# A change to a kernel

A Trainium2 kernel in raw Bass. Each change is traced through the code before it is run; then its result is given, and at the end why.

## The inputs

From the reference program:

~~~python
D_MODEL = 1024
BATCH = 1
SEQ = 256
DEPTH = 2
N_A = DEPTH // 2
N_B = DEPTH - N_A
N_META = 16
POOL_WINDOWS = (2, 4, 8, 16)
N_POOL_GROUPS = len(POOL_WINDOWS)
POOL_GROUP_DIM = D_MODEL // N_POOL_GROUPS
MAX_WINDOW = max(POOL_WINDOWS)
N_HEADS = 8
QK_NOPE_DIM = 128
QK_ROPE_DIM = 64
V_HEAD_DIM = 128
Q_LORA_RANK = 384
KV_LORA_RANK = 256
ROPE_THETA = 10000.0
ATTN_SCALE = (QK_NOPE_DIM + QK_ROPE_DIM) ** -0.5
Q_BLOCK = 128
N_EXPERT_GROUPS = 4
EXPERTS_PER_GROUP = 8
N_EXPERTS = N_EXPERT_GROUPS * EXPERTS_PER_GROUP
TOP_K_IN_GROUP = 2
D_EXPERT = 256
MOE_GROUP_ROWS = 256
RMS_EPS = 1e-6
NEG_INF = -1e30
D_FF = 2816
NORM_EPS = 1e-6
NSA_HEADS = 8
NSA_KV_HEADS = 2
NSA_GROUP = NSA_HEADS // NSA_KV_HEADS
NSA_HEAD_DIM = 64
CMP_BLOCK = 32
CMP_STRIDE = 16
SEL_BLOCK = 64
SEL_TOPK = 16
WINDOW = 512
FORCE_SCORE = 1e4
SSD_HEADS = 16
SSD_HEAD_DIM = 64
SSD_D_INNER = SSD_HEADS * SSD_HEAD_DIM
SSD_GROUPS = 2
SSD_STATE = 128
SSD_CONV = 4
SSD_CHUNK = 128
SSD_NORM_EPS = 1e-5
def setup_inputs(seed=0):
    out = dict(first_inputs(seed))
    for name, value in second_inputs(seed + 1).items():
        if name != "x":
            out[name + "_2"] = value
    return out
def setup_inputs(seed=0):
    import zlib
    import numpy as np
    out = dict(_drawn_inputs(seed))
    spreads = {}
    factors = {'b_q_norm': 3.362,
     'router_g_bias': 3.202,
     'a_cmp_pe_k_2': 191.128,
     'a_cmp_pe_v_2': 8.0,
     'c_w1_2': 8.0,
     'c_w2_2': 8.0,
     'c_ln_b_2': 5.739,
     'c_k_k_2': 7.438}
    for name, (base, spread) in spreads.items():
        noise = np.random.default_rng([zlib.crc32(name.encode()), seed]).standard_normal(out[name].shape)
        drawn = base * np.exp(spread * noise) if base else spread * noise
        out[name] = __import__('jax').numpy.asarray(drawn.astype(out[name].dtype))
    for name, factor in factors.items():
        out[name] = (out[name] * factor).astype(out[name].dtype)
    return out
~~~

## The kernel

This version passes the check below. Parts that the changes do not touch are left out, as marked.

~~~python
import math
from contextlib import ExitStack
import numpy as np
import concourse.bass as bass
from concourse import mybir
F32 = mybir.dt.float32
F32R = mybir.dt.float32r
ALU = mybir.AluOpType
ACT = mybir.ActivationFunctionType
AX = mybir.AxisListType.X
P = 128
D = 1024
KT = D // P
SEQ = 256
# ... lines 15 to 23 left out
ROPE = 64
V_DIM = 128
# ... lines 26 to 28 left out
N_GROUPS = 4
PER_GROUP = 8
# ... lines 31 to 33 left out
CAP = 32
# ... lines 35 to 38 left out
HD = 64
# ... lines 40 to 51 left out
RC = 32
# ... lines 53 to 58 left out
C_ID, C_ONE, C_CAUSAL, C_TRI, C_ROT, C_HEAD = 0, 128, 256, 384, 512, 640
# ... lines 60 to 62 left out
C_IOTA = C_RWK + 2 * RC
C_HSEL = C_IOTA + 8
# ... lines 65 to 70 left out
def constants():
# ... lines 72 to 83 left out
    inv = (np.float32(10000.0) ** (-np.arange(0, ROPE, 2, dtype=np.float32) / np.float32(ROPE))).astype(np.float32)
# ... lines 85 to 109 left out
SLOTS = 10
UNIT = 2048
# ... lines 112 to 259 left out
    def at(self, n):
        return self.sem, self.base + n
    def one(self):
        self.given += 1
        return self.sem, 1
# ... lines 265 to 269 left out
class Stream:
    def __init__(self, nc, ins):
        self.nc = nc
        with nc.sbuf_tensor("w_rounded", [P, SLOTS, UNIT], F32R) as self.rounded:
# ... lines 274 to 276 left out
        self.units, at = [], {}
# ... lines 278 to 291 left out
        self.slot, self.before, self.turn = [], [], []
# ... lines 293 to 324 left out
        more = ctx.enter_context(self.nc.sbuf_tensor(label, [P, n, UNIT], F32, side="right"))
# ... lines 326 to 344 left out
class Core:
    def __init__(self, nc, ins):
# ... lines 347 to 351 left out
        with nc.sbuf_tensor("rs", [P, 2, L1], F32) as self.rs:
            pass
        self.spread = nc.alloc_sbuf_tensor("spread", [P, 2, L1], F32R)
# ... lines 355 to 357 left out
        self.ps = nc.alloc_psum_tensor("ps", [P, 8, 512], F32)
# ... lines 359 to 363 left out
    def sig(self, name):
        if name not in self.signals:
            self.signals[name] = self.spare.pop() if self.spare else Signal(self.nc, name)
        return self.signals[name].begin()
    def retire(self, *names):
        for name in names:
            self.spare.append(self.signals.pop(name))
# ... lines 371 to 375 left out
    def con(self, at, n=P):
        return self.cst[:, at:at + n]
    def col(self, name, i=0, n=1):
        at = VEC_AT[name] + i
# ... lines 380 to 386 left out
        self.name, self.x, self.store, self.T, self.token_tiles, self.by, self.after, self.onto = name, x, store, T, tiles, by, after, onto
# ... lines 388 to 396 left out
        self.K, self.group = K, group
        self.loads = [(g, b) for g in group for b in range(len(g.loads))]
    def run(self, before, banks=8):
        K, nc, S = self.K, self.K.nc, self.K.stream
# ... lines 401 to 403 left out
        tiles = []
# ... lines 405 to 466 left out
def pool_mixer(K):
    nc, I, S = K.nc, K.ins, K.stream
    gt = KT // POOL_G
    band_unit, w_unit = S.take("pool_band"), S.take("pool_w")
    with ExitStack() as ctx:
# ... lines 472 to 484 left out
        eps_set, squared_a, squared_v, rooted, inverse = (K.sig(n) for n in ("eps_set", "squared", "squared_v", "rooted", "inverse"))
# ... lines 486 to 532 left out
        def _(act):
# ... lines 534 to 540 left out
            nc.scalar.activation(st[:, 1], st[:, 0], ACT.Sqrt, bias=eps, scale=1.0 / D).then_inc(*rooted.one())
# ... lines 542 to 553 left out
        def _(dve):
# ... lines 555 to 562 left out
            dve.wait_ge(*rooted.at(1))
            nc.vector.reciprocal(st[:, 2], st[:, 1]).then_inc(*inverse.one())
# ... lines 565 to 595 left out
REST = 32 + N_META
def moe(K, layer, gain):
    nc, S = K.nc, K.stream
    with ExitStack() as ctx:
# ... lines 600 to 603 left out
        with nc.sbuf_tensor(f"x_all_{layer}", [P, KT + 1, L1], F32) as x_all:
# ... lines 605 to 615 left out
        S.borrowed = [(flat(K.sq), routing["squares_read"]), (flat(K.xn), xn_free.at(1))]
# ... lines 617 to 663 left out
        S.extra, S.borrowed = [], []
def route(K, layer, room, gain, small, gate, pos, count, x, counted, placed, priced, x_taken, xl_made):
# ... lines 666 to 674 left out
    scaled, squared, summed, rooted = K.sig("scaled"), K.sig("squared"), K.sig("summed"), K.sig("rooted")
# ... lines 676 to 680 left out
    sums, lgT = K.rs[:, 0], K.rs[:, 1]
# ... lines 682 to 720 left out
    def scalar(act):
# ... lines 722 to 734 left out
        nc.scalar.activation(small[0:N_META, 2, 20:21], K.ps[0:N_META, 7, AT + 2:AT + 3], ACT.Sqrt, bias=K.eps[0:N_META, eps:eps + 1],
                             scale=1.0 / D).then_inc(*rooted.one())
# ... lines 737 to 748 left out
    def vector(dve, choose_first, copy_first, copy_second, copy_last):
        def do(ins):
            link(dve, K.dve_step, ins)
        v = nc.vector
        S = lambda a, b: small[:, :, a:b]
        groups = lambda ap: ap.rearrange("p t (g e) -> p t g e", g=N_GROUPS)
        of_group = S(12, 16).rearrange("p t (g e) -> p t g e", e=1).to_broadcast([P, 3, N_GROUPS, PER_GROUP])
# ... lines 756 to 763 left out
        dve.wait_ge(*rooted.at(1))
        v.reciprocal(S(21, 22), S(20, 21)).then_inc(*inverse.one())
# ... lines 766 to 775 left out
        v.tensor_tensor(S(0, 4), G, S(8, 9).to_broadcast([P, 3, 4]), ALU.subtract).then_inc(*ex.one())
# ... lines 777 to 783 left out
        do(v.scalar_tensor_tensor(out=S(24, 32), in0=S(40, 48), scalar=NEG, in1=S(24, 32), op0=ALU.mult, op1=ALU.add))
# ... lines 785 to 789 left out
        v.tensor_tensor(groups(mask), in_group(24), of_group, ALU.mult).then_inc(*chosen.one())
# ... lines 791 to 820 left out
        v.tensor_tensor(groups(gate[:]), in_group(32), of_group, ALU.mult).then_inc(*priced.one())
# ... lines 822 to 824 left out
def experts_in_slots(K, layer, ctx, xs, gate, pos, x, placed, x_taken, xl_made, xn_free, gu, dn, gu_done, dn_done):
    nc, S = K.nc, K.stream
# ... lines 827 to 830 left out
    sel, selr = sb("sel", [P, 2, 2, P], F32R), sb("sel_rest", [REST, 2, P], F32R)
# ... lines 832 to 843 left out
    def tensor(pe, first=False):
# ... lines 845 to 880 left out
        def gate_up(i, ks, ahead=False):
            for k in ks:
                pe.wait_ge(*S.arrived(gu[KT * i + k]))
                w = S.buf(gu[KT * i + k])
                for j in range(4):
                    R = slice(j * CAP, (j + 1) * CAP)
# ... lines 887 to 897 left out
        def down(i, halves=(0, 1), ks=range(ET)):
            pe.wait_ge(hidT_made.sem, i + 1)
            for half in halves:
                if i:
                    pe.wait_ge(y_split.sem, 2 * i - 1 + half)
                for k in ks:
                    u = dn[4 * i + 2 * half + k]
                    pe.wait_ge(*S.arrived(u))
                    for j in range(4):
                        R = slice(j * CAP, (j + 1) * CAP)
# ... lines 908 to 1085 left out
    nc, S = K.nc, K.stream
# ... lines 1087 to 1089 left out
    tiles = [flat(buf)[:, n * L1:(n + 1) * L1] for buf in room for n in range(flat(buf).shape[1] // L1)]
# ... lines 1091 to 1205 left out
    nc, S = K.nc, K.stream
# ... lines 1207 to 1262 left out
        last = K.nc.tensor.matmul(out, low[:, w], oh[:, i], start=False, stop=k == HEADS - 1)
    return last
def mla_heads(K, oT, passing, first_parts):
    nc, S = K.nc, K.stream
# ... lines 1267 to 1272 left out
    tiles = [(0, what, i) for what, i in MLA_TILES] + [(p, what, i) for p in (1, 2, 3) for what, i in MLA_TILES_LATER]
    with ExitStack() as ctx:
# ... lines 1275 to 1286 left out
        rs = K.rs[:, 1]
# ... lines 1288 to 1297 left out
        hk_made, hq_made, sq_made, summed, rooted = K.sig("hk_made"), K.sig("hq_made"), K.sig("squared"), K.sig("summed"), K.sig("rooted")
# ... lines 1299 to 1323 left out
        def _(pe):
# ... lines 1325 to 1364 left out
            def turn_tail(i):
                pe.wait_ge(*tail_copied.at(i + 1))
                nc.tensor.transpose(K.ps[:, 4 + tails[i] % 2, V_DIM:2 * V_DIM], lsq[:, i, 0:V_DIM], K.con(C_ID)).then_inc(*tail_turned.one())
# ... lines 1368 to 1393 left out
            for u in range(n + 2):
                if u < n and not (units[u][0] == "head" and units[u][1] % 2):
# ... lines 1396 to 1401 left out
                    if kind == "head":
                        for t, lo, hi in parts:
                            for j in range(2):
                                nc.tensor.matmul(K.ps[:, (u + j) % 2, lo:hi], qn[:, i + j, t * P:(t + 1) * P], kn[:, i + j, 0:hi - lo], start=True, stop=False)
                            for j in range(2):
                                R = slice(j * ROPE, (j + 1) * ROPE)
# ... lines 1408 to 1410 left out
                    else:
                        for j in range(4):
                            nc.tensor.matmul(K.ps[32 * j:32 * j + 32, u % 2, 0:L1], qn[:, 4 * i + j, L1 - 32:], kn[:, 4 * i + j], start=True, stop=False,
                                             tile_position=(0, 32 * j))
                        for j in range(4):
                            R = slice(j % 2 * ROPE, (j % 2 + 1) * ROPE)
                            mm = nc.tensor.matmul(K.ps[32 * j:32 * j + 32, u % 2, 0:L1], qr[R, 2 * i + j // 2, L1 - 32:], kr[R], start=False, stop=True,
                                                  tile_position=(j % 2 * ROPE, 32 * j))
# ... lines 1419 to 1437 left out
                if 1 <= u <= n:
# ... lines 1439 to 1445 left out
                    for at in (64 * i, 64 * i + 32) if kind == "tail" else ():
                        mm = nc.tensor.matmul(K.ps[at:at + N_META, 2 + w % 2, 2 * P:W], Pr[:, w % 3, 2 * P:L1], K.con(C_ID), start=True, stop=True,
                                              tile_position=(0, at))
# ... lines 1449 to 1454 left out
                if u >= 2:
# ... lines 1456 to 1466 left out
                    else:
                        for kt in range(3):
                            for j in range(4):
                                h, at = 4 * i + j, kt * P + 32 * j
                                row = h // 2 * 32 if kt == 2 else 0
                                R, col = slice(row, row + Q_TILES_1[kt][1]), (h % 2 if kt == 2 else h) * V_DIM
# ... lines 1473 to 1481 left out
        def _(act):
            def root(summed, bank, scale, to, made):
                act.wait_ge(*summed.at(1))
                nc.scalar.activation(to, K.ps[:, bank, 0:L1], ACT.Sqrt, bias=K.eps[:, 0:1], scale=scale).then_inc(*made.one())
# ... lines 1486 to 1544 left out
        def _(dve):
# ... lines 1546 to 1582 left out
            dve.wait_ge(*rooted.at(1))
# ... lines 1584 to 1658 left out
class PostNorm:
    def __init__(self, K, gain, factor, rows_at=4):
        self.K, self.gain, self.grow, self.rows_at = K, gain, factor ** -2, rows_at
        K.posts += 1
        sig = lambda name: K.sig(f"post_{name}_{K.posts % 2}")
# ... lines 1664 to 1674 left out
        nc, K = self.K.nc, self.K
# ... lines 1676 to 1682 left out
        nc, K = self.K.nc, self.K
# ... lines 1684 to 1691 left out
    def vector(self, dve):
        nc, K = self.K.nc, self.K
        for t in range(2):
            dve.wait_ge(*self.squared.at(t + 1))
            nc.vector.reciprocal(self.ss[:, 2, t:t + 1], self.ss[:, 1, t:t + 1]).then_inc(*self.inverse.one())
# ... lines 1697 to 1699 left out
        nc, K = self.K.nc, self.K
# ... lines 1701 to 1705 left out
        self.K, self.post, self.free_at, self.eps = K, post, post.rows_at, 1e-6
# ... lines 1707 to 1728 left out
class AfterExperts:
    def __init__(self, K):
        self.K, self.free_at, self.eps = K, 0, 1e-12
        self.squared, self.added, self.summed = K.sig("norm_squared"), K.sig("norm_squared_v"), K.sig("norm_summed")
        self.rooted, self.inverse = K.sig("norm_rooted"), K.sig("norm_inverse")
# ... lines 1734 to 1747 left out
        K, nc = self.K, self.K.nc
# ... lines 1749 to 1751 left out
    def late_scalar(self, act, n, bank):
        K, nc = self.K, self.K.nc
        if 4 <= n < 4 + KT:
            nc.scalar.activation(self.sq[:, n - 4, 0:SEQ], self.src(n - 4), ACT.Square).then_inc(*self.squared.one())
        if n == len(FF_ORDER):
            act.wait_ge(*self.summed.at(1))
            nc.scalar.activation(K.rs[:, 0, 0:SEQ], bank, ACT.Sqrt, bias=K.eps[:, 0:1], scale=1.0 / D).then_inc(*self.rooted.one())
    def late_vector(self, dve, n):
        K, nc = self.K, self.K.nc
# ... lines 1761 to 1764 left out
        if n == len(FF_ORDER):
            dve.wait_ge(*self.rooted.at(1))
# ... lines 1767 to 1770 left out
    def settled(self, pe):
        pe.wait_ge(*self.rooted.at(1))
# ... lines 1773 to 1775 left out
class NormAfterPost:
    def __init__(self, K, post, gain, X):
        self.K, self.post, self.gain, self.X = K, post, gain, X
        self.squared, self.summed, self.rooted = K.sig("norm_squared"), K.sig("norm_summed"), K.sig("norm_rooted")
# ... lines 1780 to 1783 left out
        K, nc = self.K, self.K.nc
# ... lines 1785 to 1789 left out
    def scalar(self, act, between=None):
        K, nc = self.K, self.K.nc
# ... lines 1792 to 1797 left out
        nc.scalar.activation(K.rs[:, 0, 0:SEQ], self.total(), ACT.Sqrt, bias=K.eps[:, 0:1], scale=1.0 / D).then_inc(*self.rooted.one())
    def root(self, dve, between=None):
        K, nc = self.K, self.K.nc
# ... lines 1801 to 1805 left out
        dve.wait_ge(*self.rooted.at(1))
        link(dve, self.inverse, nc.vector.reciprocal(K.rs[:, 1, 0:SEQ], K.rs[:, 0, 0:SEQ]))
    def make(self, dve, k):
        K, nc = self.K, self.K.nc
# ... lines 1810 to 1815 left out
def ffn(K, name, g_in, g_out, entry):
    nc, S = K.nc, K.stream
# ... lines 1818 to 1821 left out
    with ExitStack() as ctx:
# ... lines 1823 to 1831 left out
        rs = K.rs[:, 1, 0:SEQ]
        x_high, x_split, squared, summed = K.sig("x_high"), K.sig("x_split"), K.sig("squared"), K.sig("squares_added")
        totalled, rooted = K.sig("summed"), K.sig("rooted")
# ... lines 1835 to 1842 left out
        last = len(FF_ORDER) - 1
# ... lines 1844 to 1853 left out
        def _(pe):
# ... lines 1855 to 1902 left out
            for n, (what, i) in enumerate(FF_ORDER[0:last]):
# ... lines 1904 to 1910 left out
                if i == 0:
                    pe.wait_ge(*rooted.at(1))
# ... lines 1913 to 1929 left out
        def _(act):
# ... lines 1931 to 1962 left out
            nc.scalar.activation(K.rs[:, 0, 0:SEQ], total, ACT.Sqrt, bias=K.eps[:, root_eps:root_eps + 1], scale=1.0 / D).then_inc(*rooted.one())
# ... lines 1964 to 1978 left out
        def _(dve):
# ... lines 1980 to 1990 left out
            def scale(b):
                dve.wait_ge(*added.at(b + 1))
                nc.vector.tensor_tensor(z[:, b % 2], z[:, b % 2], K.rs[:, 1:2, 0:SEQ].to_broadcast([P, 2, SEQ]), ALU.mult).then_inc(*scaled.one())
# ... lines 1994 to 2017 left out
            dve.wait_ge(*rooted.at(1))
# ... lines 2019 to 2039 left out
def nsa_ssd(K, post, gain, post_gain):
    nc = K.nc
    X = K.xn[:, :, 0:SEQ]
    with ExitStack() as outer:
        joined = outer.enter_context(nc.sbuf_tensor("joined", [P, 2, 512 + SSD_INNER], F32))
        with ExitStack() as ctx:
# ... lines 2046 to 2050 left out
            with ExitStack() as inner:
# ... lines 2052 to 2054 left out
                def lies_under(name, shape):
                    with nc.sbuf_tensor(name, shape, F32R) as under:
# ... lines 2057 to 2072 left out
def project_tokens(K, post, gain, X, qkv, tv):
    nc, S = K.nc, K.stream
# ... lines 2075 to 2077 left out
    bank = lambda n: banks[n % 7]
    total, by_token = K.ps[:, turned, 0:SEQ], K.ps[:, turned, SEQ:SEQ + 2]
    with ExitStack() as ctx:
# ... lines 2081 to 2084 left out
        inv = sb("ab_inv", [P, 2, 2], F32)
# ... lines 2086 to 2094 left out
        squared, added, summed, rooted, inverse = (K.sig(s) for s in ("norm_squared", "squares_added", "norm_summed", "norm_rooted", "norm_inverse"))
# ... lines 2096 to 2171 left out
        def _(act):
# ... lines 2173 to 2198 left out
            nc.scalar.activation(K.rs[:, 0, 0:SEQ], total, ACT.Sqrt, bias=K.eps[:, 0:1], scale=1.0 / D).then_inc(*rooted.one())
# ... lines 2200 to 2206 left out
        def _(dve):
# ... lines 2208 to 2217 left out
            def store(m):
                dve.wait_ge(*made.at(m + 1))
                v.tensor_tensor(qkv[:, m], K.ps[:, bank(m), 0:SEQ], K.rs[:, 1, 0:SEQ], ALU.mult).then_inc(*stored.one())
# ... lines 2221 to 2239 left out
            dve.wait_ge(*rooted.at(1))
# ... lines 2241 to 2251 left out
def branches(K, X, qkv, tv, xbc, z, cv, rows, dta, acs, joined, ahead, WH, XH, XL):
    nc, S = K.nc, K.stream
# ... lines 2254 to 2256 left out
    row = rows[:, 0:3 * SSD_HEADS].rearrange("p (j h) -> p j h", j=3)
# ... lines 2258 to 2272 left out
    with ExitStack() as ctx:
# ... lines 2274 to 2295 left out
        far_turned, far_copied, far_pv, far_out = K.sig("far_turned"), K.sig("far_copied"), K.sig("far_pv"), K.sig("far_out")
# ... lines 2297 to 2318 left out
        def _(pe):
# ... lines 2320 to 2398 left out
            def compress_in(part, parts):
# ... lines 2400 to 2404 left out
                for l in range(CMP_BLOCK * part // parts, CMP_BLOCK * (part + 1) // parts):
                    for v in range(2):
                        for j in range(2):
                            R = slice(64 * v, 64 * v + 64)
# ... lines 2409 to 2464 left out
            for u in range(n + 2):
                if u < n and u % 2 == 0:
# ... lines 2467 to 2469 left out
                    for t, lo, hi in parts:
                        for v in range(NSA_KV):
                            R = slice(64 * v, 64 * v + 64)
# ... lines 2473 to 2580 left out
        def _(dve):
            v = nc.vector
            do = lambda ins: link(dve, K.dve_step, ins)
            bc = lambda ap: ap.to_broadcast([P, 8, N_CMP])
            def rotated(i):
                dve.wait_ge(*rot_made.at(i + 1))
                rot = K.rs[:, i % 2, 0:SEQ]
# ... lines 2588 to 2607 left out
            for j, x in enumerate((roped[:, 4], qkv[:, 5])):
                for a in range(2):
                    last = v.tensor_tensor(xs[:, j, a].rearrange("p (b r) -> p b r", r=half), x.rearrange("p (b r) -> p b r", r=half),
                                           peT[:, j:j + 1, a * half:(a + 1) * half].to_broadcast([P, SEQ // half, half]), ALU.add)
# ... lines 2612 to 2646 left out
            for t in range(2):
                for kv in range(NSA_KV):
                    last = v.scalar_tensor_tensor(out=pc[:, t, 4 * kv:4 * kv + 4], in0=Sf[:, t, kv, :, 0:N_CMP], scalar=scale,
                                                  in1=madd[:, t:t + 1].to_broadcast([P, 4, N_CMP]), op0=ALU.mult, op1=ALU.add)
# ... lines 2651 to 2663 left out
            do(v.reciprocal(pst[:, :, :, 1:2], pst[:, :, :, 0:1]))
            do(v.tensor_tensor(pst[:, :, :, 1:2], pst[:, :, :, 1:2], gates[:].rearrange("p t (h c) -> p t h c", c=3)[:, :, :, 0:1], ALU.mult))
            v.tensor_tensor(both(pc[:]), both(pc[:]), both(pst[:, :, :, 1:2]).to_broadcast([P, 16, N_CMP]), ALU.mult).then_inc(*far_ready.one())
# ... lines 2667 to 2681 left out
            for u in range(n + 3):
# ... lines 2683 to 2693 left out
                if u >= 3:
# ... lines 2695 to 2698 left out
                    do(v.reciprocal(st[:, w % 4, :, 2:3], st[:, w % 4, :, 1:2]))
# ... lines 2700 to 2709 left out
                elif u == 9:
                    dve.wait_ge(*fill_made.at(made_at["decayed"]))
                    v.tensor_tensor(cb[:].rearrange("p c g n -> p (c g) n"), K.ps[:, 7].rearrange("p (x n) -> p x n", x=4),
                                    K.con(C_TRI).rearrange("p (a n) -> p a n", a=1).to_broadcast([P, 4, P]), ALU.mult).then_inc(*cb_taken.one())
                elif u in (11, 14):
                    c = (u - 11) // 3
                    dve.wait_ge(*fill_taken.at(taken_at[f"turn_{2 * c + 1}"]))
                    v.tensor_tensor(hp(xd[:, c]), hp(xt[:, c]), dt[:, c].rearrange("p (h a) -> p h a", a=1).to_broadcast([P, SSD_HEADS, HD]), ALU.mult)
def ssd_chunks(K, cv, z, dta, acs, ahead, chunks, row, normw, joined, name, gain):
    nc, S = K.nc, K.stream
# ... lines 2720 to 2725 left out
    with ExitStack() as ctx:
        def sb(name, shape):
            return ctx.enter_context(nc.sbuf_tensor(name, shape, F32))
        def rounded(label, shape):
            return ctx.enter_context(nc.sbuf_tensor(f"{label}_{K.next()}", shape, F32R))
        xs, xd, bt, cb = ahead
        def sbi(name, shape):
            return chunks.enter_context(nc.sbuf_tensor(name, shape, F32))
# ... lines 2734 to 2744 left out
        gated, rooted = K.sig("gated"), K.sig("rooted")
# ... lines 2746 to 2759 left out
        def _(pe):
            def decays(u):
# ... lines 2762 to 2764 left out
                for j in range(4):
                    h = g * HG + q * 4 + j
                    mm = nc.tensor.matmul(K.ps[:, u % 2, j * P:(j + 1) * P], dta[:, c, h:h + 1].to_broadcast([P, P]), K.con(C_TRI), start=True, stop=True)
# ... lines 2768 to 2796 left out
            def turn(m):
                for j in range(2):
                    for t in range(2):
                        at = (2 * m + j) * P
                        mm = nc.tensor.transpose(turned(m)[:, j, t * P:(t + 1) * P], joined[:, t, at:at + P], K.con(C_ID))
# ... lines 2802 to 2845 left out
        def _(act):
            def squares(c):
# ... lines 2848 to 2853 left out
                nc.scalar.activation(ms[:, c, :, 1:2], ms[:, c, :, 0:1], ACT.Sqrt, bias=K.eps[:, 1:2], scale=1.0 / (HG * HD)).then_inc(*rooted.one())
# ... lines 2855 to 2877 left out
        def _(dve):
            v = nc.vector
            do = lambda ins: link(dve, K.dve_step, ins)
            heads = lambda ap: wide(ap).to_broadcast([P, SSD_HEADS, HD])
            def relative(u):
# ... lines 2883 to 2887 left out
                do(v.tensor_tensor(seg[:, u % 3], K.ps[:, u % 2].rearrange("p (j l) -> p j l", j=4),
                                   wide(acs[:, c, 0, h:h + 4]).to_broadcast([P, 4, P]), ALU.subtract))
                v.tensor_scalar(seg[:, u % 3], seg[:, u % 3], 0.0, None, ALU.min).then_inc(*s_ready.one())
            def weigh(u):
                c, g, q = units[u]
                dve.wait_ge(*e_made.at(u + 1))
                v.tensor_tensor(seg[:, u % 3], seg[:, u % 3], cb[:, c, g:g + 1].to_broadcast([P, 4, P]), ALU.mult).then_inc(*ready.one())
# ... lines 2895 to 2926 left out
            for g in range(SSD_GROUPS):
                last = v.tensor_tensor(hp(off[:, g * 512:(g + 1) * 512]), hp(K.ps[:, 6 + g]),
                                       wide(acs[:, 1, 2, g * HG:(g + 1) * HG]).to_broadcast([P, HG, HD]), ALU.mult)
# ... lines 2930 to 2932 left out
            def normalise(c):
                dve.wait_ge(*rooted.at(c + 1))
                do(v.reciprocal(ms[:, c, :, 0:1], ms[:, c, :, 1:2]))
# ... lines 2936 to 2957 left out
    K.retire("off_read", "rows_normed", "rows_turned")
    return post
def rwkv(K, post, gain, post_gain):
    nc, S = K.nc, K.stream
    flat = lambda buf: buf[:].rearrange("p f t -> p (f t)")
    by_chunk = lambda ap: ap.rearrange("p (c n) -> p c n", c=N_RC)
    with ExitStack() as ctx:
        def sb(name, shape):
            return ctx.enter_context(nc.sbuf_tensor(name, shape, F32))
        def lies_under(name, shape):
            with nc.sbuf_tensor(name, shape, F32R) as under:
# ... lines 2969 to 2977 left out
        with ExitStack() as inner:
            def sbi(name, shape):
                return inner.enter_context(nc.sbuf_tensor(name, shape, F32))
            k, sg, a = (sbi(f"rw_{n}", [P, KT, SEQ]) for n in ("k", "sg", "a"))
            under_kp = lies_under("rw_kp_rounded", [P, KT, SEQ])
            kp = sbi("rw_kp", [P, N_RC, QW])
            ar = sbi("rw_ar", [P, KT, 2, SEQ])
            kk = sbi("rw_kk", [P, KT, SEQ])
            cl = sbi("rw_cl", [P, KT, N_RC])
# ... lines 2987 to 2992 stand in the diff
            nv = [by_chunk(flat(b)[:, 0:2 * D]) for b in (K.xn, K.sq)]
            kv = [(flat(k) if c < 4 else flat(a))[:, c % 4 * 512 + c // 4 * 512:(c % 4 + 1) * 512 + c // 4 * 512] for c in range(N_RC - 1)]
            kv = [x.rearrange("p (f i) -> p f i", i=HD) for x in kv]
            wv = [S.take("c_w_v", j) for j in range(4)]
            rows = S.take("ln_rows")
            gate_units = [S.take("c_g2a"), S.take("c_g2b")]
            rwkv_inverse(K, a, k, r, kk, ar, bp, kp, sc, mix_v, v, g, wv, rows, kv, tm, nv, flat(sg), flat(K.xn), y, st)
            tm = tm.rearrange("p (t u) -> p u t", t=RC)
            rwkv_chunks(K, ar, cl, bp, kv, sc, tm, nv, y, flat(a), flat(sg), low, gate_units, st, kp)
            K.retire("rs_made", "sa_ready_a", "kv_made", "kv_taken", "vc_ready")
# ... lines 3003 to 3006 left out
RW_TILES = [(what, m) for m in range(KT) for what in "wa"] + [("g", 0), ("g", 1)] + [("k", f) for f in range(KT)] + [("r", f) for f in range(KT)]
RW_SPLIT = [("k", f) for f in range(KT)] + [("r", f) for f in range(KT)]
def rwkv_factors(K, norm, r, k, sg, a, kk, ar, cl, low, mix_v, mix_r, under_v, under_r, under_kp):
    nc, S = K.nc, K.stream
    X, xx = norm.X, K.sq[:, :, 0:SEQ]
    c1, c2 = xx, X
    bend, kend = c1, kk
# ... lines 3014 to 3020 stand in the diff
        mix = {"k": mixed[:, 0], "g": mixed[:, 1], "r": mix_r, "v": mix_v}
        with nc.sbuf_tensor("rw_by_mu_rounded", [P, D], F32R) as under_mu:
            pass
        by_mu = ctx.enter_context(nc.sbuf_tensor("rw_by_mu", [P, KT, 2, 64], F32))
        more = ctx.enter_context(nc.sbuf_tensor("rw_w_high", [P, D], F32R))
        by_feat = lambda ap: ap.rearrange("p (f t) -> p f t", t=SEQ)
        x_h = {"k": by_feat(under_v[:, 0:KT * SEQ]), "r": by_feat(under_mix[:, 1])}
# ... lines 3028 to 3032 left out
        raised, summed, rooted = K.sig("squared"), K.sig("summed"), K.sig("rooted")
        edge, shifted, mu_applied = K.sig("edge"), K.sig("shifted"), K.sig("mu_applied")
        inv_in, spread, cum, cexp = K.sig("inv_in"), K.sig("tile_made"), K.sig("exp_asked"), K.sig("exp_done")
# ... lines 3036 to 3059 left out
        def _(pe):
# ... lines 3061 to 3075 left out
            def product(what, m):
# ... lines 3077 to 3080 left out
                if what in "wa":
                    j = "wa".index(what)
                    R = slice(64 * j, 64 * j + 64)
                    pe.wait_ge(*S.arrived(second))
                    pe.wait_ge(*lora_taken.at(j + 1))
                    mm = nc.tensor.matmul(out, S.buf(second)[R, m * P:(m + 1) * P], K.rs[R, j, 0:SEQ], start=True, stop=True)
# ... lines 3087 to 3095 left out
            pe.wait_ge(*S.arrived(first))
            pe.wait_ge(*mu_applied.at(1))
            for kt in range(KT):
                pe.wait_ge(*norm.made.at(kt + 1))
                nc.tensor.matmul(K.ps[:, 4, 0:SEQ], S.buf(first)[:, kt * P:(kt + 1) * P], X[:, kt], start=kt == 0, stop=False)
                pe.wait_ge(*shifted.at(kt + 1))
                mm = nc.tensor.matmul(K.ps[:, 4, 0:SEQ], by_mu[:, kt].rearrange("p j c -> p (j c)"), xx[:, kt], start=False, stop=kt == KT - 1)
            mm.then_inc(*lora_made.one())
# ... lines 3104 to 3109 stand in the diff
                in_three("k", f)
# ... lines 3111 to 3126 stand in the diff
        @block.scalar
        def _(act):
            def high_weight(what, m):
                s = RW_SPLIT.index((what, m))
                if what == "k" and m < 4:
                    act.wait_ge(*S.arrived(unit_of(what, m)))
                if what == "k" and m == 3:
                    act.wait_ge(*lora_made.at(1))
# ... lines 3135 to 3147 left out
            def take(what, m):
# ... lines 3149 to 3156 left out
                else:
                    nc.scalar.copy(k[:, m], ps)
                    last = nc.scalar.activation(kk[:, m], ps, ACT.Copy, scale=K.col("c_k_k_2", m))
                last.then_inc(*taken_a.one())
                if what == "k":
                    act.wait_ge(*taken_a.now())
                    nc.scalar.activation(ar[:, m, 0], kk[:, m], ACT.Square).then_inc(*raised.one())
            norm.scalar(act, first_two)
            high_weight("k", 2)
            act.wait_ge(*lora_made.at(1))
            nc.scalar.activation(K.rs[0:64, 0, 0:SEQ], K.ps[0:64, 4, 0:SEQ], ACT.Tanh).then_inc(*lora_taken.one())
            nc.scalar.copy(K.rs[64:128, 1, 0:SEQ], K.ps[64:128, 4, 0:SEQ]).then_inc(*lora_taken.one())
            for m in range(KT):
# ... lines 3170 to 3175 stand in the diff
            high_mix("r")
            act.wait_ge(*cum.at(1))
            nc.scalar.activation(c2, c1, ACT.Exp, scale=rate).then_inc(*cexp.one())
            link(act, K.act_step, nc.scalar.activation(c1, c1, ACT.Exp, scale=-rate))
            nc.scalar.copy(cl[:], ch(c2)[:, :, :, RC - 1]).then_inc(*cexp.one())
            for f in range(KT):
                take("k", f)
                high_weight(*RW_SPLIT[f + 4])
# ... lines 3184 to 3190 stand in the diff
        def _(dve):
            v_ = nc.vector
            do = lambda ins: link(dve, K.dve_step, ins)
            def receptance(f):
                n = at_tile["r", f]
                dve.wait_ge(*made.at(n + 1))
                link(dve, taken_v, v_.tensor_tensor(ar[:, f, 1], c2[:, f], K.ps[:, n % 4, 0:SEQ], ALU.mult))
                v_.scalar_tensor_tensor(out=r[:, f], in0=ar[:, f, 1], scalar=K.col("c_r_k_2", f), in1=k[:, f], op0=ALU.mult, op1=ALU.mult)
            def to_end(dst, src, f):
# ... lines 3200 to 3205 stand in the diff
                for j, what in enumerate("wa"):
                    mu = K.col("c_mu_2", 8 * RW_MU[what], KT).rearrange("p (k a) -> p k a", a=1).to_broadcast([P, KT, 64])
                    last = v_.tensor_tensor(by_mu[:, :, j], plain[:, :, j], mu, ALU.mult)
                last.then_inc(*mu_applied.one())
                split_weight("k", 0)
            def split_weight(what, m):
                s = RW_SPLIT.index((what, m))
                dve.wait_ge(*w_high.at(s + 1))
                v_.tensor_tensor(low_weight(what, m), full_weight(what, m), high_parts[s], ALU.subtract).then_inc(*w_split.one())
            def split_mix(what):
                for kt in range(KT):
                    dve.wait_ge(*x_high.at(8 * (what == "r") + kt + 1))
                    v_.tensor_tensor(x_l[what][:, kt], mix[what][:, kt], x_h[what][:, kt], ALU.subtract).then_inc(*x_split.one())
            norm.root(dve, apply_mu)
            dve.wait_ge(*edge.at(1))
            def shift(kt):
                dve.wait_ge(*norm.made.at(kt + 1))
                v_.tensor_tensor(xx[:, kt], K.xn[:, kt, 0:SEQ], X[:, kt], ALU.subtract).then_inc(*shifted.one())
# ... lines 3224 to 3229 left out
            for what, kt in RW_MIX_ORDER:
                v_.scalar_tensor_tensor(out=mix[what][:, kt], in0=xx[:, kt], scalar=K.col("c_mu_2", 8 * RW_MU[what] + kt), in1=X[:, kt],
                                        op0=ALU.mult, op1=ALU.add).then_inc(*mix_made.one())
            split_mix("k")
            keep = ar[:, 0, 1]
            do(v_.memset(keep, 1.0))
            do(v_.memset(ch(ar[:, :, 1])[:, 0, :, 0:1], 0.0))
            dve.wait_ge(*mix_made.now())
            dve.wait_ge(*taken_at[at_tile["w", KT - 1]])
            for f in range(KT):
                last = v_.tensor_tensor_scan(c1[:, f], keep, sg[:, f], 0.0, ALU.mult, ALU.add)
# ... lines 3241 to 3244 left out
            for f in range(KT):
                last = v_.tensor_scalar(ar[:, f, 1], a[:, f], 1.0, K.col("c_k_a_2", f), ALU.subtract, ALU.mult)
# ... lines 3247 to 3250 left out
            dve.wait_ge(*cexp.at(2))
            do(v_.tensor_tensor(a[:], a[:], c1, ALU.mult))
            for f in range(KT):
                dve.wait_ge(*taken_at[at_tile["k", f]])
                do(v_.scalar_tensor_tensor(out=k[:, f], in0=ar[:, f, 1], scalar=1.0, in1=k[:, f], op0=ALU.add, op1=ALU.mult))
                last = v_.tensor_tensor(k[:, f], k[:, f], c1[:, f], ALU.mult)
                split_weight(*RW_SPLIT[f + 4])
# ... lines 3258 to 3269 stand in the diff
            split_weight("r", 7)
            dve.wait_ge(*spread.at(1))
            do(v_.tensor_tensor(kk[:], kk[:], K.ps[:, 4:8].rearrange("p b (f t) -> p (b f) t", f=2), ALU.mult))
            do(v_.tensor_tensor(a[:], a[:], kk[:], ALU.mult))
            receptance(2)
            v_.scalar_tensor_tensor(out=ar[:, :, 0, 1:], in0=c2[:, :, 0:SEQ - 1], scalar=-1.0, in1=kk[:, :, 1:], op0=ALU.mult, op1=ALU.mult)
            receptance(3)
            do(v_.tensor_scalar(ch(ar[:, :, 0])[:, :, :, 0:1], ch(kk[:])[:, :, :, 0:1], -1.0, None, ALU.mult))
# ... lines 3278 to 3285 left out
def rwkv_inverse(K, bt, kt, rk, kend, ar, bp, kp, sc, mix_v, v, g, wv, rows, kv, turned, nv, room, room2, y, st):
    nc, S = K.nc, K.stream
    bend = K.sq[:, :, 0:SEQ]
    with ExitStack() as ctx:
        square = lambda ap: ap.rearrange("p (s t) -> p s t", s=RC)
        N, T = square(room[:, 0:RC * RC]), square(room[:, RC * RC:2 * RC * RC])
        prod = square(room2[:, 0:RC * RC])
        plain = room2[:, RC * RC:RC * RC + D + 16].rearrange("p (q n) -> p q n", q=4)
# ... lines 3294 to 3305 left out
        tok = lambda c: slice(c * RC, (c + 1) * RC)
        quad = lambda q: slice(q * RC, (q + 1) * RC)
# ... lines 3308 to 3314 left out
        def _(pe):
            def by_values(n):
# ... lines 3317 to 3320 left out
                for c in (2 * b, 2 * b + 1):
                    for g in range(4):
                        at = c % 2 * QW + g * HD
                        for q in range(4):
                            R = quad(q)
                            mm = nc.tensor.matmul(K.ps[R, nv_bank(n), at:at + HD], sc[R, 4 * c + g, 2 + j], vc[c][R, g * HD:(g + 1) * HD], start=True, stop=True)
                mm.then_inc(*nv_made.one())
            def to_state(chunks):
                for c in chunks:
                    pe.wait_ge(*vc_at(c))
                    for g in range(4):
                        h, par = divmod(g, 2)
                        at = c % 4 * P + h * HD
                        for q in range(4):
                            R = quad(q)
                            mm = nc.tensor.matmul(K.ps[64 * par:64 * par + 64, q, at:at + HD], kp[R, c, g * HD:(g + 1) * HD], vc[c][R, g * HD:(g + 1) * HD],
                                                  start=True, stop=True)
                    mm.then_inc(*kv_made.one())
            def scores(j, src, half):
                if j:
                    pe.wait_ge(*masked.at(half + 1))
                for i in range(8):
                    c, h = 4 * half + i // 2, i % 2
                    for par in range(2):
                        rows = slice(64 * par, 64 * par + 64)
                        at = i * 2 * RC
                        for q in range(4):
                            mm = nc.tensor.matmul(K.ps[quad(q), 2 * half + par, at:at + 2 * RC], src[rows, 4 * h + q, tok(c)], ar[rows, 4 * h + q, :, tok(c)],
                                                  start=True, stop=True)
                mm.then_inc(*made.one())
            def ends(n):
# ... lines 3352 to 3356 left out
                for s in range(2):
                    c = 2 * (n % 4) + s
                    for h in range(2):
                        at = s * QW + h * P
                        for q in range(4):
                            mm = nc.tensor.matmul(K.ps[quad(q), n % 4, at:at + P], src[:, 4 * h + q, tok(c)], K.con(C_ID), start=True, stop=True, tile_position=(0, q * RC))
# ... lines 3363 to 3373 left out
            def bonus(half):
                if half:
                    pe.wait_ge(*v_taken.at(3))
                for f in range(KT):
                    at = f % 4 * 4 + f // 4 * 2
                    mm = nc.tensor.matmul(K.ps[:, bonus_bank(half), at:at + 2], rk[:, f, half * P:(half + 1) * P], K.con(C_HSEL, 2), start=True, stop=True)
                mm.then_inc(*plain_made.one())
            def to_quads(c):
# ... lines 3382 to 3384 left out
                R = quad(c % 4)
                for q in range(4):
                    mm = nc.tensor.matmul(K.ps[quad(q), 4 + c % 2, 0:QW + 4], K.cst[R, C_ID + c % 4 * RC:C_ID + (c % 4 + 1) * RC], plain[R, q],
                                          start=True, stop=True, tile_position=(c % 4 * RC, q * RC))
# ... lines 3389 to 3475 left out
        def _(dve):
# ... lines 3477 to 3479 left out
            vv.memset(T[:].rearrange("p s t -> p (s t)")[:, 0:RC * RC:RC + 1], 1.0)
            def mask_scores(j, half):
                dve.wait_ge(*made.at(2 * j + half + 1))
                to_u = sc[:, 16 * half:16 * half + 16, 2 * j:2 * j + 2].rearrange("p (u r) w t -> p u r w t", r=2)
                for w in range(2):
                    mask = K.con(C_RWK + w * RC, RC).rearrange("p (a b t) -> p a b t", a=1, b=1).to_broadcast([P, 8, 2, RC])
# ... lines 3486 to 3497 left out
            def centre(chunks):
                n = chunks.stop - chunks.start
                of = st[:, 0, 4 * chunks.start:4 * chunks.stop].rearrange("p (c h) a -> p c h a", h=4).to_broadcast([P, n, 4, HD])
                to = centred if chunks.start == 0 else y[:, chunks]
                vv.scalar_tensor_tensor(out=heads(to), in0=of, scalar=-1.0 / HD, in1=heads(v[:, chunks, 0:QW]), op0=ALU.mult, op1=ALU.add).then_inc(*vc_ready.one())
            for t in range(RC - 1):
                if t in mask_at:
                    mask_scores(1, mask_at[t])
                if t == RC - 5:
                    total(slice(0, 4))
                n, m = RC - 1 - t, t + 1
                pr = prod[:].rearrange("p s t -> p (s t)")[:, 0:n * m].rearrange("p (n m) -> p n m", m=m)
                coef = N[:, t + 1:, t:t + 1].to_broadcast([P, n, m])
                do(vv.tensor_tensor(pr, coef, T[:, t:t + 1, 0:m].to_broadcast([P, n, m]), ALU.mult))
# ... lines 3512 to 3519 left out
            bon = v[:, :, QW:].rearrange("p c (h a) -> p c h a", a=1).to_broadcast([P, N_RC, 4, HD])
            do(vv.tensor_tensor(heads(g[:]), heads(v[:, :, 0:QW]), bon, ALU.mult))
            dve.wait_ge(*S.arrived(rows))
            vv.tensor_tensor(g[:], g[:], ln[:, 1:2].to_broadcast([P, N_RC, QW]), ALU.add)
def rwkv_chunks(K, ar, cl, bp, kv, sc, tm, nv, y, room, room2, low, gate_units, st, scratch):
    nc = K.nc
    with ExitStack() as ctx:
        S, Sd = (room2[:, j * KT * HD:(j + 1) * KT * HD].rearrange("p (f i) -> p f i", i=HD) for j in range(2))
# ... lines 3528 to 3534 left out
        quad = lambda q: slice(q * RC, (q + 1) * RC)
# ... lines 3536 to 3542 left out
        def _(pe):
            def read_state(c, j):
                tok = slice(c * RC, (c + 1) * RC)
                for a, par, q in place:
                    rows = slice(64 * par, 64 * par + 64)
                    mm = nc.tensor.matmul(K.ps[quad(q), par, (2 * j + a) * HD:(2 * j + a + 1) * HD], ar[rows, 4 * a + q, j, tok], S[rows, 4 * a + q],
                                          start=True, stop=True)
                return mm
            def gate(c):
                tok = slice(c * RC, (c + 1) * RC)
                for w, x, first in ((ga, low[:, 0, tok], True), (gb, low[0:GATE_LORA - P, 1, tok], False)):
                    for q in range(4):
                        nc.tensor.matmul(K.ps[quad(q), 4 + c, QW:2 * QW], x, w[:, q * QW:(q + 1) * QW], start=first, stop=not first, tile_position=(0, q * RC))
# ... lines 3556 to 3587 left out
        def _(act):
            for c in range(N_RC):
# ... lines 3590 to 3594 left out
                if c == 5:
                    act.wait_ge(*K.act_step.now())
                    nc.scalar.activation(st[:, 1, 0:16], st[:, 0, 0:16], ACT.Sqrt, bias=K.eps[:, 2:3], scale=1.0 / HD)
        @block.vector
        def _(dve):
            vv = nc.vector
            for c in range(N_RC):
                if c:
                    dve.wait_ge(*as_made.at(c))
                    vv.tensor_tensor(of_g(W), of_par[:, :, :, 0], of_g(nv[0][:, c]), ALU.add).then_inc(*w_ready.one())
                    if c < N_RC - 1:
                        link(dve, K.dve_step, vv.tensor_tensor(Sd[:], S[:], cl[:, :, c:c + 1].to_broadcast([P, KT, HD]), ALU.mult))
# ... lines 3607 to 3626 left out
        last = K.nc.scalar.activation(scratch[:, h * HD:(h + 1) * HD], y[:, c, h * HD:(h + 1) * HD], ACT.Square, accum_out=st[:, 0, 4 * c + h])
    last.then_inc(*K.act_step.one())
def rwkv_output(K, y, low, g, rows, st, scratch, gate_units, name, gain):
    nc, S = K.nc, K.stream
    half_c, half_n = N_RC // 2, 2 * N_RC
    with ExitStack() as ctx:
        def rounded(label, shape):
            return ctx.enter_context(nc.sbuf_tensor(f"{label}_{K.next()}", shape, F32R))
        fh, fl = rounded("feat_h", [P, KT, SEQ]), rounded("feat_l", [P, KT, SEQ])
        wh, wl = rounded("out_wh", [P, KT, D]), rounded("out_wl", [P, KT, D])
        root_made = K.sig("rooted")
# ... lines 3638 to 3650 left out
        bank = lambda m: K.ps[:, 6 + m if m < 2 else m - 2]
        tokens = lambda feat, m: feat[:, :, 2 * RC * m:2 * RC * (m + 1)]
# ... lines 3653 to 3657 left out
        wide = lambda j, i: stat(j, i).to_broadcast([P, half_n, HD])
# ... lines 3659 to 3662 left out
        def _(pe):
            def gates(i):
                for s in range(2):
                    of_half = range(i * half_c + s, (i + 1) * half_c, 2)
                    for c in of_half:
                        tok = slice(c * RC, (c + 1) * RC)
                        for q in range(4):
                            R = slice(q * RC, (q + 1) * RC)
                            nc.tensor.matmul(K.ps[R, c // 2, s * QW:(s + 1) * QW], low[:, 0, tok], S.buf(ga)[:, q * QW:(q + 1) * QW],
                                             start=True, stop=False, tile_position=(0, q * RC))
                    for c in of_half:
                        tok = slice(c * RC, (c + 1) * RC)
                        for q in range(4):
                            R = slice(q * RC, (q + 1) * RC)
                            mm = nc.tensor.matmul(K.ps[R, c // 2, s * QW:(s + 1) * QW], low[0:GATE_LORA - P, 1, tok], S.buf(gb)[:, q * QW:(q + 1) * QW],
                                                  start=False, stop=True, tile_position=(0, q * RC))
# ... lines 3679 to 3716 left out
        def _(act):
# ... lines 3718 to 3720 left out
            def root():
                act.wait_ge(*K.act_step.now())
                nc.scalar.activation(stat(1, 1), stat(0, 1), ACT.Sqrt, bias=K.eps[:, 2:3], scale=1.0 / HD).then_inc(*root_made.one())
# ... lines 3724 to 3784 left out
    K = Core(nc, ins)
# ... lines 3786 to 3816 left out
~~~

## The check

Each version is built for the chip and then run in the instruction-level simulator with its race detector on. The run must end, and the outputs must be finite and agree with the reference within bounds. A version can fail by a data race, a semaphore race, a deadlock, NaN or inf, wrong values, a read of memory that it has not written, or a refusal by the build. The simulator fills memory that was never written with NaN and refuses most reads of bytes that still belong to an earlier tile.

## Change 1, to the kernel above

~~~diff
--- before.py
+++ after.py
@@ -2987,6 +2987,7 @@
             by_feat = lambda buf: flat(buf).rearrange("p (k t) -> p k t", t=SEQ)
             mix_v = by_feat(g)
             rwkv_factors(K, NormAfterPost(K, post, gain, K.xn[:, :, 1:SEQ + 1]), r, k, sg, a, kk, ar, cl, low, mix_v, by_feat(kp), under_v, under_r, under_kp)
+            K.retire("heads_set", "heads_turned", "heads_ready")
             bp = sbi("rw_bp", [P, N_RC, QW])
             sc = sbi("rw_sc", [P, 32, 4, RC])
             tm = flat(kk)[:, RC * RC:2 * RC * RC]
@@ -3014,7 +3015,9 @@
     ch = lambda ap: ap.rearrange("p f (c t) -> p f c t", t=RC)
     rate = -math.exp(-0.5)
     with ExitStack() as ctx:
-        inv = ctx.enter_context(nc.sbuf_tensor("rw_inv", [P, 2, 2 * KT], F32))
+        sel = ctx.enter_context(nc.sbuf_tensor("rw_sel", [P, 2, RC], F32))
+        sel_wide, sel_turned, inv = kk[:, 0].rearrange("p (c n) -> p c n", c=2), K.rs[:, 0, 0:SEQ].rearrange("p (c n) -> p c n", c=2), K.rs[:, 1, 0:SEQ]
+        heads_set, heads_turned, heads_ready = K.sig("heads_set"), K.sig("heads_turned"), K.sig("heads_ready")
         with nc.sbuf_tensor("rw_mix_rounded", [P, 2, KT * SEQ], F32R) as under_mix:
             pass
         mixed = ctx.enter_context(nc.sbuf_tensor("rw_mix", [P, 2, KT, SEQ], F32))
@@ -3104,6 +3107,10 @@
             for m in range(KT):
                 product("w", m)
                 product("a", m)
+            pe.wait_ge(*heads_set.at(1))
+            for c in range(2):
+                mm = nc.tensor.transpose(K.ps[:, 5, c * P:(c + 1) * P], sel_wide[:, c], K.con(C_ID))
+            mm.then_inc(*heads_turned.one())
             product("g", 0)
             product("g", 1)
             for f in range(KT):
@@ -3111,16 +3118,16 @@
             in_three("r", 0)
             pe.wait_ge(*raised.at(KT))
             for t in range(2):
-                for f in range(KT):
-                    mm = nc.tensor.matmul(K.ps[:, 6, 2 * KT * t + 2 * f:2 * KT * t + 2 * f + 2], ar[:, f, 0, t * P:(t + 1) * P], K.con(C_HSEL, 2),
-                                          start=True, stop=True)
+                for q in range(4):
+                    mm = nc.tensor.matmul(K.ps[q * RC:(q + 1) * RC, 6, 0:SEQ], sel[:, t], ar[:, 2 * q + t, 0], start=t == 0, stop=t == 1, tile_position=(0, q * RC))
             mm.then_inc(*summed.one())
             in_three("r", 1)
             pe.wait_ge(*inv_in.at(1))
-            for f in range(KT):
-                for t in range(2):
-                    mm = nc.tensor.matmul(K.ps[:, 4 + f // 2, f % 2 * SEQ + t * P:f % 2 * SEQ + (t + 1) * P], ar[:, f, 0, t * P:(t + 1) * P], K.con(C_ID),
-                                          start=True, stop=True)
+            pe.wait_ge(*heads_ready.at(1))
+            for f in (0, 2, 4, 6, 1, 3, 5, 7):
+                R = slice(f // 2 * RC, (f // 2 + 1) * RC)
+                mm = nc.tensor.matmul(K.ps[:, 4 + f // 2, f % 2 * SEQ:(f % 2 + 1) * SEQ], sel_turned[R, f % 2], inv[R], start=True, stop=True,
+                                      tile_position=(f // 2 * RC, 0))
             mm.then_inc(*spread.one())
             for f in range(2, KT):
                 in_three("r", f)
@@ -3170,6 +3177,8 @@
                 take("w", m)
                 take("a", m)
             high_mix("k")
+            act.wait_ge(*heads_turned.at(1))
+            nc.scalar.copy(K.rs[:, 0, 0:SEQ], K.ps[:, 5, 0:SEQ]).then_inc(*heads_ready.one())
             high_weight("k", 3)
             take("g", 0)
             take("g", 1)
@@ -3184,7 +3193,7 @@
             high_weight("r", 4)
             high_weight("r", 5)
             act.wait_ge(*summed.at(1))
-            nc.scalar.activation(inv[:], K.ps[:, 6, 0:4 * KT].rearrange("p (t h) -> p t h", t=2), ACT.Sqrt).then_inc(*rooted.one())
+            nc.scalar.activation(inv, K.ps[:, 6, 0:SEQ], ACT.Sqrt).then_inc(*rooted.one())
             for f in range(6, KT):
                 high_weight("r", f)
         @block.vector
@@ -3200,6 +3209,13 @@
                 end = cl[:, f].rearrange("p (c a) -> p c a", a=1).to_broadcast([P, N_RC, RC])
                 v_.tensor_tensor(ch(dst)[:, f], ch(src)[:, f], end, ALU.mult)
             v_.memset(K.xn[:, :, 0:1], 0.0).then_inc(*edge.one())
+            v_.memset(sel[:], 0.0)
+            do(v_.memset(sel_wide, 0.0))
+            for c in range(2):
+                v_.tensor_copy(sel[:, c, 2 * c:2 * c + 2], K.con(C_HSEL, 2))
+                of_group = sel_wide[:, c].rearrange("p (q n) -> p q n", n=RC)[:, :, 2 * c:2 * c + 2]
+                last = v_.tensor_copy(of_group, K.con(C_HSEL, 2).rearrange("p (a n) -> p a n", a=1).to_broadcast([P, 4, 2]))
+            last.then_inc(*heads_set.one())
             def apply_mu():
                 dve.wait_ge(*S.arrived(first))
                 plain = S.buf(first).rearrange("p (k j c) -> p k j c", k=KT, j=2)
@@ -3258,12 +3274,8 @@
             split_weight("r", 4)
             split_weight("r", 5)
             dve.wait_ge(*rooted.at(1))
-            do(v_.tensor_scalar(inv[:], inv[:], 1e-12, None, ALU.max))
-            do(v_.reciprocal(inv[:], inv[:]))
-            for t in range(2):
-                each = inv[:, t].rearrange("p (f h a) -> p f h a", h=2, a=1).to_broadcast([P, KT, 2, HD])
-                last = v_.tensor_copy(ar[:, :, 0, t * P:(t + 1) * P].rearrange("p f (h d) -> p f h d", h=2), each)
-            last.then_inc(*inv_in.one())
+            do(v_.tensor_scalar(inv, inv, 1e-12, None, ALU.max))
+            v_.reciprocal(inv, inv).then_inc(*inv_in.one())
             receptance(0)
             split_weight("r", 6)
             receptance(1)
~~~

### Trace

1. The hunks in order.
- `rwkv`: retires three signals after `rwkv_factors`.
- Allocation: `rw_inv` [P,2,16] goes and `rw_sel` [P,2,32] comes. `sel_wide` lies in `kk[:, 0]`, `sel_turned` in `K.rs[:, 0, 0:SEQ]`, `inv` in `K.rs[:, 1, 0:SEQ]`. There are three new signals.
- PE: two transposes into bank 5 after the w/a products.
- PE: the sums go to bank 6 through `sel`; the spread goes to banks 4 to 7 through `sel_turned` and `inv`.
- ACT: copies bank 5 to `K.rs[:, 0]`, then takes the root of all of bank 6, 0:256, into `inv`.
- DVE: builds `sel` and `sel_wide` at the start; later a clamp and a reciprocal over [P,256], and the broadcast copies into `ar` are gone.

2. Signals. `K.sig` creates or reuses three, each begun in this call, and `K.retire` pops those same names after the block. Each gets one increment: `heads_set` on DVE's last copy, `heads_turned` on the second transpose, `heads_ready` on ACT's copy. Each wait is `.at(1)`, so no partial count can satisfy one. The body of `begin` and the number of semaphores in use are left out, so a limit cannot be checked.

3. Space. The old tensor took 2·16·4 = 128 bytes a partition and the new one takes 2·32·4 = 256, a growth of 128. The total cannot be formed from the printed lines.

4. Building the selectors on DVE. `v_.memset(sel[:], 0.0)` carries no increment, and the next line is `do(v_.memset(sel_wide, 0.0))`. Can `tensor_copy(sel[:, c, 2*c:2*c+2], ...)` race with the first memset? The Trainium skill gives the VectorE queue as strict FIFO, and a step increment on the second memset, waited for by `link`, stands after the first has drained through the same pipe. For c=0 columns 0:2 of `sel[:, 0]` get the two head columns; for c=1 columns 2:4 of `sel[:, 1]`. `of_group` has shape [P,4,2], and its source is [P,1,2] broadcast to [P,4,2]: equal shapes. The four copies touch disjoint bytes. `last` is the c=1 copy to `sel_wide`, the final instruction, so `heads_set` covers `sel` too.

5. Does anything else hold `kk[:, 0]` then? The printed writers are `take("k", 0)` on ACT and later DVE products. `take("k", f)` comes after `act.wait_ge(*heads_turned.at(1))` in ACT's program, and `heads_turned` follows both PE reads. The rounded parts for the three-way products are F32R views, and the printed arguments give such views for `under_v`, `under_r` and `under_kp`, none for `kk`. Lines 3028 to 3032 are left out and are not used here.

6. The transposes. `sel_wide[:, c]` is [128,128] fp32, with the identity as third operand and a PSUM output of 128 fp32 columns: c=0 in 0:128, c=1 in 128:256 of bank 5. The printed reads of products use bank `n % 4` and the lora product uses bank 4. Bank 5 is next written by the spread, f=2 and f=3. PE first waits `heads_ready.at(1)`, which ACT raises on completing its read of bank 5; that closes the overwrite.

7. `K.rs[:, 0]` held the tanh lora rows 0:64 and the norm's root before that. The w products read `K.rs[0:64, 0]`, all before the transposes in PE order; the skill says matmuls complete in program order, so `heads_turned` proves those reads done. DVE's reciprocal read of `K.rs[:, 0]` precedes `norm.made`, which PE awaited before `lora_made`. ACT's copy is therefore ordered behind both.

8. `K.rs[:, 1]`. Rows 64:128 fed the a products, and the whole of it fed the norm. ACT writes `inv` after `summed.at(1)`, which PE raises after all those products. DVE's earlier reads of the inverse lie before the last `norm.made`, which PE also awaited. Closed by `act.wait_ge(*summed.at(1))`.

9. The sums by hand. For t=0, q=0: lhsT `sel[:, 0]` is [128,32], rhs `ar[:, 0, 0]` is [128,256], the output partitions 0:32 of bank 6, tile (0,0), start. Middle, t=0, q=3: `ar[:, 6, 0]` to partitions 96:128 with `tile_position=(0, 96)`. Last, t=1, q=3: `ar[:, 7, 0]`, accumulating. Does a start for q=1 wipe q=0's bits? The zero region is bank × written quadrant, so each quadrant has its own group. Result: row 32q+2t+h holds the sum for f=2q+t, head h; rows 4 to 31 of each quadrant are written as zeros. ACT reads no unwritten PSUM. `raised.at(KT)` still orders the squares.

10. Zero rows: the root is 0, the clamp gives 1e-12, the reciprocal 1e12, finite. They meet zeros in `sel_turned`, and 0·1e12 is 0, so no NaN arises.

11. The spread. `sel_wide[p, c, 32q+2c+h]` is the head column, so `sel_turned[32q+2c+h, c, p]` is 1 where p belongs to head h. For f=0: rows 0:32, c=0, rows 0 and 1 of `inv`. For f=5: R = 64:96, c=1, rows 66 and 67, which hold f = 2·2+1. For f=7: R = 96:128, rows 98 and 99. The values match. Outputs are bank 4+f//2, half f%2, what DVE reads as `K.ps[:, 4:8]`.

12. Row tiles colliding in a bank? Bank 4+f//2 is written only with row tile 32·(f//2): f=0 and f=1 both use row 0 in bank 4, f=6 and f=7 row 96 in bank 7. Different row tiles always have different banks here, which meets the skill's rule that they may not access one bank at the same time. The second start clears bits in a bank with no group still open. Both operands start at R and the output at partition 0, agreeing with `(f//2*RC, 0)`. Bank 6 was read by the root before `rooted`, and `inv_in` follows that.

13. Removed copies into `ar[:, :, 0]`. The next DVE write there, `ar[:, :, 0, 1:]`, follows `spread.at(1)`, after PE's sums read it. `inv_in` now sits on the reciprocal, whose input was waited for through `do`.

14. Deadlock? ACT stops for `heads_turned` after all w/a takes and `high_mix("k")`. PE reaches the transposes needing only those takes and the early `heads_set`. DVE's `split_mix("k")` needs `x_high` from `high_mix("k")`, already issued. The g products wait behind the transposes, and `take("g", 0)` behind ACT's copy: no cycle among printed lines.

15. Weighing. No fault was found. The riskiest access is ACT's overwrite of `K.rs[:, 0]` and the reuse of `kk[:, 0]`, both closed by `act.wait_ge(*heads_turned.at(1))`. What remains is unseen space, semaphore count and the omitted buffer lines. The forecast is that the version passes.

Verdict before the run: it passes the check (chance of passing: 83 in 100).

### Result

The version passed the check.

## Why change 1 passed

A near version failed with a data race:

~~~text
PsumBankConflict: PSUM bank conflict (core 0): PE WRITE(ps) and the earlier PE WRITE(ps) both use PSUM bank 4, partitions 0-31, and nothing orders them: the earlier instruction is PE instruction #6441 and engine PE is only synchronized with PE instructions through #6416. PSUM collision: two Tensor Engine matmuls from different row tiles (stationary operands at SBUF partitions 0 and 32, tiling mode 32x128) write the same PSUM bank quadrant (partitions 0-127 and 0-127) without ordering. The PE array runs different row tiles of one tiling mode concurrently; on trn2 this is NRT error 1004 (PSUM_COLLISION) at 4 or more fp32 columns per matmul and silently wrong sums at 1-2 columns.
[cut]
~~~

From that version to this one:

~~~diff
--- before.py
+++ after.py
@@ -3120,13 +3120,13 @@
             for t in range(2):
                 for q in range(4):
-                    mm = nc.tensor.matmul(K.ps[q * RC:(q + 1) * RC, 6, 0:SEQ], sel[:, t], ar[:, 4 * t + q, 0], start=t == 0, stop=t == 1, tile_position=(0, q * RC))
+                    mm = nc.tensor.matmul(K.ps[q * RC:(q + 1) * RC, 6, 0:SEQ], sel[:, t], ar[:, 2 * q + t, 0], start=t == 0, stop=t == 1, tile_position=(0, q * RC))
             mm.then_inc(*summed.one())
             in_three("r", 1)
             pe.wait_ge(*inv_in.at(1))
             pe.wait_ge(*heads_ready.at(1))
-            for f in (0, 2, 5, 7, 1, 3, 4, 6):
-                R = slice(f % 4 * RC, (f % 4 + 1) * RC)
-                mm = nc.tensor.matmul(K.ps[:, 4 + f // 2, f % 2 * SEQ:(f % 2 + 1) * SEQ], sel_turned[R, f // 4], inv[R], start=True, stop=True,
-                                      tile_position=(f % 4 * RC, 0))
+            for f in (0, 2, 4, 6, 1, 3, 5, 7):
+                R = slice(f // 2 * RC, (f // 2 + 1) * RC)
+                mm = nc.tensor.matmul(K.ps[:, 4 + f // 2, f % 2 * SEQ:(f % 2 + 1) * SEQ], sel_turned[R, f % 2], inv[R], start=True, stop=True,
+                                      tile_position=(f // 2 * RC, 0))
             mm.then_inc(*spread.one())
             for f in range(2, KT):
~~~

The riskiest place is the spread. Its eight matmuls contract over 32 rows each, so the PE array runs them as row tiles, and two of them write each of banks 4 to 7. The deciding rule is in the message and in the Trainium skill's PSUM page: matmuls from different row tiles of one tiling mode may not write one bank quadrant without ordering.

`R = slice(f // 2 * RC, (f // 2 + 1) * RC)` takes the row from the same `f // 2` that picks bank `4 + f // 2`. Bank 4 is written only from row 0 (f = 0 and 1), bank 5 from 32, bank 6 from 64, bank 7 from 96.

The near version had `f % 4`. There f = 0 and f = 1 both wrote bank 4, from stationary partitions 0 and 32, the bank and partitions its message prints; they are likely the pair. Its order, `(0, 2, 5, 7, 1, 3, 4, 6)`, kept four matmuls on four banks but put no wait between the two halves.

The values still match because the sums moved too: `ar[:, 2 * q + t, 0]` puts f = 2q + t in quadrant q, rows 2t and 2t + 1, and `[:, :, 2 * c:2 * c + 2]` sets ones in the same columns. Four quadrants of bank 6 hold separate accumulation groups. The chip itself: not run.

The trace in hindsight. The forecast was right. Step 12 decided it, with the row tile and bank of each f; steps 9 and 11 close the values. Step 14 is false where PE reaches the transposes "needing only those takes and the early `heads_set`": `product` also waits on `S.arrived(second)` and `lora_taken.at(j + 1)`, and the lora product before it on `mu_applied`, `norm.made` and `shifted`. None of these printed waits depends on the new signals.

Steps 2, 3 and 5 rested in part on left-out lines: the body of `begin`, the space total, and the buffers behind the three-way products. The pass settles these for the build and the simulator only, along with the reuse of `kk[:, 0]` and `K.rs`.

To carry over. When a change splits a contraction into 32-row tiles, list the row tile and PSUM bank of every matmul; two row tiles of one tiling mode may share a bank quadrant only with ordering between them, and issue order alone does not give it.
